# A change to a kernel

A Trainium2 kernel in Tile. Each change is traced through the code before it is run; then its result is given, and at the end why.

## The inputs

From the reference program:

~~~python
D_MODEL = 1024
BATCH = 1
SEQ = 512
DEPTH = 1
GRID_W = 64
CTX_LEN = 256
N_Q_HEADS = 8
N_KV_HEADS = 2
HEAD_DIM = 64
GROUP = N_Q_HEADS // N_KV_HEADS
ATTN_DIM = N_Q_HEADS * HEAD_DIM
KV_DIM = N_KV_HEADS * HEAD_DIM
CONV_DIM = D_MODEL - ATTN_DIM
MIX_DIM = ATTN_DIM + CONV_DIM
CONV_K = 3
OFF_K = ATTN_DIM
OFF_V = OFF_K + KV_DIM
OFF_B = OFF_V + KV_DIM
OFF_C = OFF_B + CONV_DIM
OFF_U = OFF_C + CONV_DIM
MIX_IN_DIM = OFF_U + CONV_DIM
D_FF = 2816
N_MOD = 9
ROPE_THETA = 10000.0
Q_BLOCK = 128
ATTN_SCALE = HEAD_DIM ** -0.5
EPS = 1e-6
D_MIX = D_MODEL
RET_HEADS = 4
RET_WIDTH = D_MIX // 2
RET_DK = RET_WIDTH // RET_HEADS
RET_DV = RET_WIDTH // RET_HEADS
GLA_HEADS = 4
GLA_WIDTH = D_MIX - RET_WIDTH
GLA_DV = GLA_WIDTH // GLA_HEADS
GLA_DK = GLA_DV // 2
GLA_RANK = 16
GLA_GATE_NORM = 16.0
CHUNK = 64
ROPE_BASE = 10000.0
N_KEYS = 128
N_EXPERTS = N_KEYS * N_KEYS
PEER_HEADS = 8
PEER_TOPK = 16
PEER_DQ = 256
PEER_BLOCK = 128
N_MOD_2 = 6
IN_COLS = sum(IN_SIZES)
def setup_inputs(seed=0):
    out = dict(first_inputs(seed))
    for name, value in second_inputs(seed + 1).items():
        if name != "x":
            out[name + "_2"] = value
    return out
def setup_inputs(seed=0):
    import zlib
    import numpy as np
    out = dict(_drawn_inputs(seed))
    spreads = {}
    factors = {'norm_ffn1': 4.836,
     'q_norm': 8.0,
     'k_norm': 8.0,
     'attn_out_norm': 3.888,
     'conv_out_norm': 3.896,
     'norm_ffn2': 5.283,
     'norm1_w_2': 5.11,
     'norm2_w_2': 4.561,
     'gla_gk_bias_f_2': 7.121,
     'gla_gk_bias_b_2': 7.716,
     'norm_f_w_2': 2.837}
    for name, (base, spread) in spreads.items():
        noise = np.random.default_rng([zlib.crc32(name.encode()), seed]).standard_normal(out[name].shape)
        drawn = base * np.exp(spread * noise) if base else spread * noise
        out[name] = __import__('jax').numpy.asarray(drawn.astype(out[name].dtype))
    for name, factor in factors.items():
        out[name] = (out[name] * factor).astype(out[name].dtype)
    return out
~~~

## The kernel

This version passes the check below. Parts that the changes do not touch are left out, as marked.

~~~python
from contextlib import ExitStack
import numpy as np
import concourse.bass as bass
import concourse.tile as tile
from concourse import mybir
F32 = mybir.dt.float32
F16 = mybir.dt.float16
U32 = mybir.dt.uint32
I32 = mybir.dt.int32
AF = mybir.ActivationFunctionType
ALU = mybir.AluOpType
AX = mybir.AxisListType.X
MUL, ADD, SUB = ALU.mult, ALU.add, ALU.subtract
P = 128
D = 1024
KT = 8
T = 512
NT = 4
TC = 256
# ... lines 20 to 23 left out
WS = 64.0
AS = 0.125
US = 4.0
# ... lines 27 to 34 stand in the diff
    j = np.arange(P)[:, None]
    i = np.arange(P)[None, :]
    f = np.float32
# ... lines 38 to 51 left out
    row, col = (t // 64).astype(f), (t % 64).astype(f)
# ... lines 53 to 66 left out
class Rot:
    def __init__(self, items):
        self.items, self.i = items, 0
    def __call__(self):
        r = self.items[self.i % len(self.items)]
        self.i += 1
        return r
# ... lines 74 to 81 left out
    def f(self, *shape, at=0):
        n = int(np.prod(shape))
        assert at + n <= self.n
        return shp(self.ap[:, at:at + n], shape)
    def h(self, *shape, at=0):
        n = int(np.prod(shape))
        assert at % 2 == 0 and n % 2 == 0 and at + n <= 2 * self.n
        return shp(self.ap[:, at // 2:(at + n) // 2].bitcast(F16), shape)
# ... lines 90 to 93 left out
def build(tc, A, cst, coff, out, stop=None, dbg=None):
# ... lines 95 to 98 left out
    psp = es.enter_context(tc.tile_pool(name="psp", bufs=1, space=bass.MemoryType.PSUM))
    drp = es.enter_context(tc.tile_pool(name="drp", bufs=1, space=bass.MemoryType.DRAM))
    es.enter_context(tc.manual_schedule())
    es.enter_context(nc.allow_non_contiguous_dma(reason="strided weight tiles"))
    V, S, G, PE, SP = nc.vector, nc.scalar, nc.gpsimd, nc.tensor, nc.sync
    arena = sb.tile([P, NARENA], F32, name="arena")
    holes = [(0, NARENA)]
    def al(n, top=False):
        n = -(-n // 8) * 8
        for i in (range(len(holes) - 1, -1, -1) if top else range(len(holes))):
            o, m = holes[i]
            if m >= n:
                if top:
                    holes[i] = (o, m - n)
                    b = Buf(arena[:, o + m - n:o + m], o + m - n, n)
                else:
                    holes[i] = (o + n, m - n)
                    b = Buf(arena[:, o:o + n], o, n)
                if holes[i][1] == 0:
                    holes.pop(i)
                return b
        raise MemoryError(f"arena: {n} wanted, {holes}")
    def fr(*bs):
        for b in bs:
            holes.append((b.off, b.n))
        holes.sort()
        i = 0
        while i + 1 < len(holes):
            if holes[i][0] + holes[i][1] == holes[i + 1][0]:
                holes[i] = (holes[i][0], holes[i][1] + holes[i + 1][1])
                holes.pop(i + 1)
            else:
                i += 1
    def room(n):
        return any(m >= n for _, m in holes)
    banks = [psp.tile([P, 512], F32, name=f"bank{i}") for i in range(8)]
    def checkpoint(name, ap):
        if dbg is not None and name in dbg:
            n = ap.shape[1:]
            o = dbg[name][:ap.shape[0], :int(np.prod(n))]
            if len(n) > 1:
                o = shp(o, tuple(n))
            G.dma_start(o, ap)
        if stop == name:
            raise Stop
    def mm(o, l, r, start=True, stop=True):
        PE.matmul(o, l, r, start=start, stop=stop)
    def tr(o, i):
        PE.transpose(o, i, (ident if i.dtype == F32 else ident16)[:i.shape[0], :i.shape[0]])
    def mm3(o, ws, xs, first=True, last=True):
        n = len(ws)
        for k in range(n):
            (wh, wl), (xh, xl) = ws[k], xs[k]
            mm(o, wh, xh, first and k == 0, False)
            mm(o, wh, xl, False, False)
            mm(o, wl, xh, False, last and k == n - 1)
    def act(o, i, f=AF.Copy, **kw):
        S.activation(o, i, f, **kw)
# ... lines 157 to 163 left out
    def stt(o, a, s, b, op0, op1):
        V.scalar_tensor_tensor(o, a, s, b, op0=op0, op1=op1)
    def tt(o, a, b, op, e=None):
        (e or V).tensor_tensor(o, a, b, op=op)
    def tsc(o, a, s, op, s2=None, op2=None, e=None):
        if op2 is None:
            (e or V).tensor_scalar(o, a, s, None, op0=op)
        else:
            (e or V).tensor_scalar(o, a, s, s2, op0=op, op1=op2)
    W4 = {k: v[0] for k, v in A.items() if len(v.shape) == 4}
    W = {k: (v[0] if len(v.shape) == 3 and v.shape[0] == 1 else v) for k, v in A.items()}
    def cdma(o, key, eng=None):
        a, n = coff[key]
        (eng or S).dma_start(o, cst[:, a:a + n])
    NSTG, NSPL = 2, 5
    stg_free = [al(2048) for _ in range(NSTG)]
    raw_free = []
    spl_free = [al(2048) for _ in range(NSPL)]
    q_load, q_raw, q_split = [], [], []
    staged, ready = {}, {}
    def pump_load():
        while q_load and stg_free:
            key, fn = q_load.pop(0)
            staged[key] = stg_free.pop(0)
            fn(staged[key])
            q_split.append(key)
    def pump_raw():
        while q_raw and raw_free:
            key, fn = q_raw.pop(0)
# ... lines 193 to 212 stand in the diff
            before = len(ready)
            pump_split(1)
            assert len(ready) > before, (key, q_split[:3], len(spl_free), len(stg_free), list(staged))
        return ready[key]
# ... lines 217 to 222 left out
    def done(key):
        spl_free.append(ready.pop(key))
    def ring(lst, n, size=2048):
        while len(lst) > n:
            fr(lst.pop())
        while len(lst) < n:
            lst.append(al(size))
    def wload(key, w, r0, nk, c0, ncol, scale=WS):
        src = w[r0:r0 + nk * P, c0:c0 + ncol].rearrange("(k p) c -> p k c", p=P)
        info[key] = (nk * ncol, scale)
        q_load.append((key, lambda b: SP.dma_start(b.f(nk, ncol), src)))
    def rload(key, eng):
        kind, c, h = key
        src = W["w_ada" if kind == "ada" else "w_mod_2"][512 * h:512 * h + 512, 512 * c:512 * c + 512]
        q_raw.append((key, lambda b: eng.dma_start(b.f(4, 512), src.rearrange("(k p) c -> p k c", p=P))))
    def wk(b, nk, ncol, c0, n=P):
        h, l = b.h(nk, ncol), b.h(nk, ncol, at=2048)
        return [(h[:, k, c0:c0 + n], l[:, k, c0:c0 + n]) for k in range(nk)]
    small = lambda n: al(n).f(n)
    ident, ones, iota = small(P), small(P), small(P)
    ident16 = al(64).h(P)
    vec, mods, mods2, sc, eps, mcol = small(256), small(144), small(96), small(32), small(8)[:, 0:1], small(64)
    rst = al(768).f(768)
    tmpb = [al(512) for _ in range(3)]
    tmps = [b.f(512) for b in tmpb]
    tmp = Rot(tmps)
    m3 = mods.rearrange("p (n j) -> p n j", j=2)
    m23 = mods2.rearrange("p (n j) -> p n j", j=2)
    mcv = mcol.rearrange("p (a k) -> p a k", k=8)
# ... lines 252 to 255 left out
    def vrow(t, name, ap, n):
        S.dma_start(rows[t][r[t]:r[t] + n, :], ap)
        vi[name] = 128 * t + r[t]
        r[t] += n
    r8 = lambda ap: ap.rearrange("(r p) -> r p", p=P)
# ... lines 261 to 274 left out
    for ch in range(11):
# ... lines 276 to 288 left out
    vrow(1, "b_mod", r8b(A["b_mod_2"]), 48)
    vrow(1, "final_norm", r8(A["final_norm"]), 8)
    vrow(1, "norm1", r8b(A["norm1_w_2"]), 8)
# ... lines 292 to 297 stand in the diff
    V.memset(eps, EPS)
    V.tensor_copy(ident16, ident)
    for t in range(2):
        tr(banks[t][:, 0:P], rows[t])
        V.tensor_copy(vec[:, P * t:P * t + P], banks[t][:, 0:P])
    col = lambda name, n=0: vec[:, vi[name] + n:vi[name] + n + 1]
# ... lines 304 to 306 left out
    XA, XB, XC = slice(0, 256), slice(256, 512), slice(512, 768)
    def ssq(r_, src, first):
        if first:
            act(r_, src, AF.Square)
        else:
            t = tmp()[:, :src.shape[-1]]
            act(t, src, AF.Square)
            tt(r_, r_, t, ADD)
    def rstd(r_, n, bank):
        b = bank[:, :r_.shape[-1]]
        mm(b, ones, r_)
        act(r_, b, AF.Sqrt, bias=eps, scale=1.0 / n)
        V.reciprocal(r_, r_)
    def split(src, hi, lo, add=0.0):
        if isinstance(add, float):
            act(hi, src)
            tt(lo, src, hi, SUB)
        else:
            act(hi, src, AF.Identity, bias=add)
            stt(lo, src, add, hi, ADD, SUB)
# ... lines 327 to 329 left out
        late = None
# ... lines 331 to 341 left out
        for _ in modnorm_g(*args):
# ... lines 343 to 345 left out
    def step(g, n=1):
        for _ in range(n):
            if next(g, 1):
                return
    def drain(g):
        for _ in g:
            pass
# ... lines 353 to 358 left out
    def hpair(b, n):
        return b.h(KT, n), b.h(KT, n, at=KT * n)
    hk = lambda h, cs=slice(None): [(h[0][:, k, cs], h[1][:, k, cs]) for k in range(h[0].shape[1])]
    b_x, b_c = al(4096), al(2048)
    xT, cT = b_x.f(KT, T), b_c.f(KT, TC)
    bk = Rot(banks)
    def to_features(tok, dst, bk=bk):
# ... lines 366 to 371 left out
    for hh, cs in ((0, XA), (1, XB)):
# ... lines 373 to 384 left out
        kind, c, h = key
# ... lines 386 to 398 left out
        m, bias = mods_of(kind)
# ... lines 400 to 416 left out
        b, b2 = banks[2 * n], banks[2 * n + 1]
# ... lines 418 to 441 left out
    for key in items[:36]:
# ... lines 443 to 445 left out
    b_h, b_hc = al(4096), al(2048)
    hx, hc = hpair(b_h, T), hpair(b_hc, TC)
    coef(0, "norm_ffn1", m3, 1, 0)
    coef(1, "norm_ffn1", m3, 1, 1)
    for cs in (XA, XB):
        drain(modnorm_x(cs, 0, m3, 0, 0))
# ... lines 452 to 469 left out
        for ch in range(11):
# ... lines 471 to 501 left out
    def ffn_out(tag, acts, ctx, gx, gc, hook, post, more=None, stat=None):
# ... lines 503 to 531 left out
        for i, cs in enumerate(([XC] if ctx else []) + [XA, XB]):
# ... lines 533 to 543 left out
        fr(*acts)
    acts = ffn("f1", True, mhook)
    coef(0, "norm_mix", m3, 4, 0)
# ... lines 547 to 554 stand in the diff
    for n in range(8):
        for hh in range(2):
            wload(("f2o", n, hh), W["w_ffn2_out"], 11 * P * hh, 11, P * n, P)
    for ch in (2, 3, 4, 5, 0, 1, 6, 7, "lr", 9, 8, 10, 11, 12, 13):
# ... lines 559 to 564 left out
    def mix_norm(cs):
# ... lines 566 to 569 left out
        else:
            drain(modnorm_x(cs, 0, m3, 3, 0))
# ... lines 572 to 589 left out
    IW = 1.0 / WS
    ring(spl_free, len(spl_free) + 2)
    fr(b_c)
    b_h2 = al(4096)
    h2 = hpair(b_h2, T)
# ... lines 595 to 602 stand in the diff
    cdma(b_rp.f(128, at=128), "sin1", SP)
# ... lines 604 to 617 stand in the diff
        mm3(b[:, 0:256], tok(hc, a), mixw[2])
        act(b_kc.f(2, 128)[:, a], b[:, 0:128], scale=IW)
        put_v(a, b[:, 128:256])
    rstd(rst[:, XB], D, banks[7])
    mix_norm(XB)
    for ch in range(2):
# ... lines 624 to 736 stand in the diff
        q = qT[:, h, P * a:P * a + P]
        n, s_ = nm(), spair()
        for j in range(2):
# ... lines 740 to 749 left out
    def ptrans(a, h, p):
        pt = ptr_().h(6, 2, P)
        for j in range(2):
# ... lines 753 to 755 left out
            src = b[:, 0:384].rearrange("p (s t) -> p s t", s=3)
            hi = pt[:, 3 * j:3 * j + 3, 0]
# ... lines 758 to 760 left out
    def pv(a, h, pt):
        o = obk[:, 64 * h:64 * h + 64]
        g = h // 4
        for st in range(6):
            mm(o, pt[:, st, 0], vv[:, st, g, 0], st == 0, False)
            mm(o, pt[:, st, 0], vv[:, st, g, 1], False, False)
            mm(o, pt[:, st, 1], vv[:, st, g, 0], False, st == 5)
        if h == 7:
# ... lines 769 to 836 stand in the diff
    ring(raw_free, 2)
    for key in items:
        rload(key, G)
    pump_raw()
    b_hc, b_c, b_ct = al(2048), al(2048), al(2048)
    hc, cT, ctok = hpair(b_hc, TC), b_c.f(KT, TC), b_ct.f(2, D)
    SP.dma_start(ctok, A["ctx_2"][0].rearrange("(a p) d -> p a d", p=P))
    def mid():
        rstd(rst[:, XB], D, banks[7])
        drain(modnorm_x(XB, 0, m3, 6, 0))
# ... lines 847 to 869 left out
    b_kc, b_cn, b_T, b_gu, b_r2, b_M, b_Q = al(8), al(512), al(768), al(512), al(512), al(512), al(1024)
# ... lines 871 to 884 left out
    cdma(b_r2.f(256, at=256), "sin2", SP)
# ... lines 886 to 929 left out
        r_ = r12[:, cs]
# ... lines 931 to 934 left out
    def norm2x(cs):
        drain(modnorm_g(xT[:, :, cs], r12[:, cs], 0, m23, 0, 0, hx[0][:, :, cs], hx[1][:, :, cs]))
# ... lines 937 to 948 left out
    pb, tb, sb_ = Rot(banks[0:3]), Rot(banks[3:5]), Rot(banks[5:7])
# ... lines 950 to 966 left out
    def to_act(dst, scale=IW, f=AF.Copy):
# ... lines 968 to 971 left out
        cb, sn = (t_[:, a:a + 1].to_broadcast([P, 4, 64]) for t_ in (cos2, sin2))
# ... lines 973 to 985 left out
    b_ro = [al(256) for _ in range(3)]
    b_kT, b_qT = al(2048), al(2048)
    kT, qT = b_kT.f(4, T), b_qT.f(4, T)
    drain(tokproj("rk", hc, range(2), to_act(rkc, IW * RKS)))
# ... lines 990 to 993 left out
    for a, _ in enumerate(tokproj("rk", hx, range(NT), to_act(rk, IW * RKS))):
# ... lines 995 to 1000 left out
    drain(tokproj("rv", hc, range(2), to_act(rvc)))
# ... lines 1002 to 1008 left out
    for a, _ in enumerate(tokproj("rv", hx, range(NT), to_act(rv))):
# ... lines 1010 to 1020 left out
    drain(fx)
# ... lines 1022 to 1046 left out
    rs_ = ret_states()
    for a, _ in enumerate(tokproj("rq", hx, range(NT), to_act(rq))):
# ... lines 1049 to 1055 left out
    for a, _ in enumerate(tokproj("rg", hx, range(NT), to_act(rg, IW, AF.Silu))):
# ... lines 1057 to 1059 left out
    drain(rs_)
# ... lines 1061 to 1095 left out
    drain(gkp)
# ... lines 1097 to 1104 left out
        ef, st = e.f(512), rst[:, 512 + 4 * c:516 + 4 * c]
# ... lines 1106 to 1108 left out
        V.tensor_reduce(st, ev, axis=AX, op=ADD)
        act(st, st, AF.Sqrt, bias=eps, scale=1.0 / P)
# ... lines 1111 to 1152 left out
    for _ in tokproj("gk", hx, range(NT), to_act(gk)):
# ... lines 1154 to 1163 left out
    drain(rc)
# ... lines 1165 to 1233 left out
    for i, _ in enumerate(tokproj("gv", hc, range(2), to_act(gvc))):
        gk_T(i)
    for i, _ in enumerate(tokproj("gv", hx, range(NT), to_act(gv))):
# ... lines 1237 to 1248 left out
    for _ in tokproj("gg", hx, range(NT), to_act(gg, IW, AF.Silu)):
        step(gs)
    units_done("gg")
    drain(gs)
# ... lines 1253 to 1257 left out
    X = [b.f(2, 2, P) for b in b_X[:2]]
# ... lines 1259 to 1262 left out
        cs = slice(P * c, P * c + P)
# ... lines 1264 to 1321 left out
    drain(gc_)
# ... lines 1323 to 1347 left out
    drain(na)
# ... lines 1349 to 1360 left out
    T0, ND, NB = P + EX, T - P - EX, (T - P - EX) // 32
    NE, GE = P, 8
    NGR = NE // GE
    ring(spl_free, 2)
    b_DT = [al(1024) for _ in range(2)]
    b_dn = [al(1024) for _ in range(2)]
    sscr = drp.tile([NPRE - NRES, P, ND], F32, name="sscr")
# ... lines 1368 to 1375 stand in the diff
        if e < NE:
            SP.dma_start(b_dn[e % 2].f(D), W["peer_down_2"][P * e:P * e + P, :])
            se[0] += 1
    def s_tr():
# ... lines 1380 to 1385 stand in the diff
        for i in range(2):
            b = trp()
            for k in range(4):
# ... lines 1389 to 1394 stand in the diff
    def s_lo():
        while trb:
            pe, dl, b, bv, dh = trb.pop(0)
# ... lines 1398 to 1402 left out
    def s_mm(half):
# ... lines 1404 to 1406 left out
        if half == 0:
            sb_now[0] = sbk()
        b, ks_ = sb_now[0], range(4 * half, 4 * half + 4)
        mm3(b[:, 0:ND], [(dh[:, k], dl[:, k]) for k in ks_], [Xd[k] for k in ks_], half == 0, half == 1)
# ... lines 1411 to 1424 stand in the diff
    act(negi, ident, scale=-IW)
    def sp(n=1):
        for _ in range(n):
            if se[2] < NPRE:
                pieces[se[3] % 4]()
                se[3] += 1
    for _ in range(2):
# ... lines 1432 to 1441 left out
        for half in range(2):
# ... lines 1443 to 1466 left out
    def bg(n):
        while n and bgq:
            g_ = bgq[0]
            if next(g_, 1):
# ... lines 1471 to 1477 stand in the diff
    for h in range(8):
        w = need(("wq", h))
        qs = b_q[0].f(2, T)
# ... lines 1481 to 1521 left out
    for gr in range(NGR):
# ... lines 1523 to 1551 left out
    for m_, c_ in ((8.0, 8.0), (5.0, 14.0), (3.0, 22.0), (1.0, 38.0)):
# ... lines 1553 to 1556 left out
    V.tensor_reduce(mx, ts_, axis=AX, op=ADD)
# ... lines 1558 to 1564 left out
    ix = [b_ix.ap[:, 0:P].bitcast(I32), b_ix.ap[:, P:P + EX].bitcast(I32)]
# ... lines 1566 to 1604 left out
    def gates(a, hook):
        hk_ = b_hk[a % 2].h(4, P)
        for q0_ in range(EX // 4 if a == 1 else 0, 32, 2):
# ... lines 1608 to 1617 left out
            for q, oh, gh in two:
# ... lines 1619 to 1622 left out
                t_ = P * a + 4 * q - T0
# ... lines 1624 to 1626 left out
    b_acc, b_ac, b_gx = [al(D), al(D)], al(P + EX), al(EX)
    b_row = [al(D) for _ in range(3)]
    ac = [b_ac.f(P), b_ac.f(EX, at=P)]
    def spread():
        for s_ in range(NS):
# ... lines 1632 to 1634 left out
    def acc_init(g_):
        for q in range(2):
            b = gbk()
            for k in range(4):
                for i in range(2):
                    x_ = hx[i][:, 4 * q + k, 0:P] if g_ == 0 else hx1.h(2, KT, P)[:, i, 4 * q + k]
# ... lines 1641 to 1658 stand in the diff
                act(c_, c_, AF.Gelu)
                tt(c_, c_, gw[:, 0].rearrange("p k h -> p (k h)") if g_ == 0 else b_gx.f(EX), MUL)
# ... lines 1661 to 1667 stand in the diff
    V.tensor_reduce(fold, ident.rearrange("p (s t) -> p t s", t=EX), axis=AX, op=ADD)
    fetch = gen_fetch()
    nf = [0]
    def fetch_to(n):
        while nf[0] < n:
            step(fetch)
            nf[0] += 1
    gcnt = [0]
# ... lines 1676 to 1685 stand in the diff
    spread()
    gates(1, ghook)
    gates_flush()
# ... lines 1689 to 1693 left out
    for a in (2, 3):
        decode(a)
        if a == 3:
            fr(b_i, b_eq, b_if, b_ij, *b_pf)
            ring(spl_free, 8 - len(ready), 1024)
# ... lines 1699 to 1705 stand in the diff
        if gr < NGR:
            SP.dma_start(b_Gt[hf].f(NB, 4, 32),
                         gscr[:, :, GE * gr + 4 * hf:GE * gr + 4 * hf + 4, :].rearrange("b p i t -> p b i t"))
    def s_back(e):
        if NRES <= e < NPRE and e not in sg:
            sg[e] = al(ND, top=True)
            SP.dma_start(sg[e].f(ND), sscr[e - NRES])
# ... lines 1713 to 1718 stand in the diff
        t = tmp()[:, 0:ND]
        stt(t.rearrange("p (b t) -> p b t", t=32), sg[e].f(NB, 32), GS, gt, MUL, MUL)
        wt[e] = (sg[e].h(ND), sg[e].h(ND, at=ND))
        act(wt[e][0], t)
        wlo.append((wt[e][1], t, wt[e][0]))
        if e % 4 == 3:
            load_gates(e // GE + 1, e // 4 % 2)
    wlo = []
# ... lines 1727 to 1737 stand in the diff
        w_lo()
        sp(1)
        pump_split(1)
    w_lo()
    lo_pe[0] = False
    while se[2] < NPRE:
# ... lines 1744 to 1752 stand in the diff
                us = [need(("up", gr, k // 2, i)) for i in range(2)]
            b = gbk()
            ws = []
            for e in range(GE):
                u = us[e // 4]
                ws.append([u.h(4, 256, at=at)[:, e % 4, P * (k % 2):P * (k % 2) + P] for at in (0, 1024)])
            mm3(b[:, 0:ND], ws, [wt[GE * gr + e] for e in range(GE)])
            if k % 2:
# ... lines 1761 to 1813 stand in the diff
        "w_ffn2_out", "final_norm", "c_2", "ctx_2", "c_ctx_2", "w_mod_2", "b_mod_2", "norm1_w_2", "norm2_w_2", "w_in_2",
        "ret_decay_f_2", "ret_decay_b_2", "gla_gk_up_f_2", "gla_gk_bias_f_2", "gla_gk_up_b_2", "gla_gk_bias_b_2",
        "w_out_2", "peer_w_q_2", "peer_k1_2", "peer_k2_2", "peer_down_2", "peer_up_2", "norm_f_w_2"]
# ... lines 1817 to 1833 left out
~~~

## The check

Each version is built for the chip and then run in the instruction-level simulator with its race detector on. The run must end, and the outputs must be finite and agree with the reference within bounds. A version can fail by a data race, a semaphore race, a deadlock, NaN or inf, wrong values, a read of memory that it has not written, or a refusal by the build. The simulator fills memory that was never written with NaN and refuses most reads of bytes that still belong to an earlier tile. Tile gives a tile its slot at its first write; tiles of one tag take their slots in the order in which the code first writes them, while other ready work may be reordered; a deadlock over slots is found when the kernel is built.

## Change 1, to the kernel above

~~~diff
--- before.py
+++ after.py
@@ -27,8 +27,11 @@
 GS = 16.0
 GW = 32768.0
 EX = 32
-NPRE, NRES, LEAD = 54, 2, 14
-NTR = 12
+NPRE, NRES, LEAD = 48, 2, 14
+TAIL = 8
+NSPM = 4
+NUP, NROW = 8, 6
+NTR, GF = 12, 42
 PRE = (4, 2, 2)
 def constants():
     c = {}
@@ -193,20 +196,35 @@
             staged[key] = raw_free.pop(0)
             fn(staged[key])
     info = {}
+    half = []
+    def pump_hi():
+        pump_load()
+        if not (q_split and spl_free):
+            return False
+        key = q_split.pop(0)
+        b, s = staged.pop(key), spl_free.pop(0)
+        m, sc_ = info[key]
+        hi, lo = s.h(m), s.h(m, at=s.n)
+        for c in range(0, m, 1024):
+            c = slice(c, min(c + 1024, m))
+            act(hi[:, c], b.f(m)[:, c], scale=sc_)
+            half.append((lo[:, c], b.f(m)[:, c], sc_, hi[:, c], MUL, SUB))
+        half.append((key, b, s))
+        return True
+    def pump_lo():
+        while half:
+            x_ = half.pop(0)
+            if len(x_) > 3:
+                stt(*x_)
+            else:
+                key, b, ready[key] = x_
+                stg_free.append(b)
+                pump_load()
     def pump_split(n=99):
         pump_load()
-        while q_split and spl_free and n > 0:
-            key = q_split.pop(0)
-            b, s = staged.pop(key), spl_free.pop(0)
-            m, sc_ = info[key]
-            hi, lo = s.h(m), s.h(m, at=s.n)
-            for c in range(0, m, 1024):
-                e = min(c + 1024, m)
-                act(hi[:, c:e], b.f(m)[:, c:e], scale=sc_)
-                stt(lo[:, c:e], b.f(m)[:, c:e], sc_, hi[:, c:e], MUL, SUB)
-            ready[key] = s
-            stg_free.append(b)
-            pump_load()
+        while n > 0 and (half or (q_split and spl_free)):
+            half or pump_hi()
+            pump_lo()
             n -= 1
     def need(key):
         while key not in ready:
@@ -292,6 +310,7 @@
     vrow(1, "norm2", r8b(A["norm2_w_2"]), 8)
     vrow(1, "attn_out", r8b(A["attn_out_norm"]), 4)
     vrow(1, "conv_out", r8b(A["conv_out_norm"]), 4)
+    vrow(1, "norm_f", r8(A["norm_f_w_2"]), 8)
     vrow(1, "conv_w", A["conv_w"][0].rearrange("c (r p) -> (c r) p", p=P), 12)
     cdma(iota, "iota")
     V.memset(ones, 1.0)
@@ -547,8 +566,9 @@
     coef(1, "norm_mix", m3, 4, 1)
     for ch in (2, 0, 1, 5, 7, 6, 8, 3, 4):
         wload(("mix", ch), W["w_mix_in"], 0, KT, 256 * ch, 256)
-    for n in range(4):
-        wload(("mixo", n), W["w_mix_out"], 0, KT, 256 * n, 256)
+    for t in range(2):
+        for n in range(2):
+            wload(("mixo", 1 - t, n), W["w_mix_out"], 512 - 512 * t, 4, 512 * n, 512)
     for ch in range(11):
         for g in range(2):
             wload(("f2", ch, g), W["w_ffn2_in"], 0, KT, DFF * g + 256 * ch, 256)
@@ -595,8 +615,8 @@
     b_qT, b_kT, b_v = al(8 * 256), al(2 * 2 * 384), al(6 * 128)
     qT, kT, vv = b_qT.h(8, T), b_kT.h(2, 2, 768), b_v.h(6, 2, 2, 64)
     b_qk = [al(640) for _ in range(NT)]
-    b_kc, b_ro, b_t1, b_t2 = al(256), al(640), al(640), al(640)
-    b_q2, b_k2, b_sm = [al(512) for _ in range(2)], [al(256) for _ in range(3)], al(96)
+    b_kc, b_ro, b_t1, b_t2 = al(256), al(512), al(640), al(512)
+    b_q2, b_k2, b_sm = [al(512) for _ in range(2)], [al(256) for _ in range(2)], al(64)
     b_rp = al(256 + 128)
     cos1, sin1, g2 = b_rp.f(NT, 32), b_rp.f(NT, 32, at=128), b_rp.f(2, 64, at=256)
     cdma(b_rp.f(128), "cos1", SP)
@@ -604,14 +624,60 @@
     SP.dma_start(g2[:, 0, :], A["q_norm"].to_broadcast([P, 64]))
     SP.dma_start(g2[:, 1, :], A["k_norm"].to_broadcast([P, 64]))
     tsc(g2[:, 0, :], g2[:, 0, :], 0.125, MUL)
-    tbk = Rot(banks[0:4])
-    gbk = Rot(banks[4:6])
-    rbk = Rot(banks[6:8])
+    tbk, rbk, gbk = Rot(banks[0:4]), Rot(banks[4:6]), Rot(banks[7:8])
     tok = lambda h, a: [(x_[:, P * a:P * a + P], y_[:, P * a:P * a + P]) for x_, y_ in hk(h)]
     def put_v(st, src):
         vs = src.rearrange("p (g d) -> p g d", g=2)
         act(vv[:, st, :, 0, :], vs, scale=IW)
         stt(vv[:, st, :, 1, :], vs, IW, vv[:, st, :, 0, :], MUL, SUB)
+    gq = lambda i, n: g2[:, i:i + 1, :].to_broadcast([P, n, 64])
+    ss = b_sm.f(6, 10)
+    def hstat(x, n, r_):
+        t = b_t1.f(n, 64)
+        act(t, x, AF.Square)
+        V.tensor_reduce(r_, t, axis=AX, op=ADD)
+        act(r_, r_, AF.Sqrt, bias=eps, scale=1.0 / 64)
+        V.reciprocal(r_, r_)
+    def hscale(x, n, r_, i):
+        tt(x, x, r_.unsqueeze(2).to_broadcast([P, n, 64]), MUL)
+        tt(x, x, gq(i, n), MUL, G if i else V)
+    def rope1(x, n, a):
+        x01, ro = x.rearrange("p h (f t) -> p h f t", t=2), b_ro.f(8, 32, 2)[:, 0:n]
+        r1, r2 = b_t1.f(n, 32), b_t2.f(2, 8, 32)[:, :, 0:n]
+        cb, sb_ = (t_[:, a:a + 1].to_broadcast([P, n, 32]) for t_ in (cos1, sin1))
+        for i, (ca, cc, op) in enumerate(((cb, sb_, SUB), (sb_, cb, ADD))):
+            tt(r2[:, i], x01[:, :, :, 1], cc, MUL, G)
+            tt(r1, x01[:, :, :, 0], ca, MUL)
+            tt(ro[:, :, :, i], r1, r2[:, i], op)
+        return b_ro.f(8, 64)[:, 0:n]
+    def put_k(st, src):
+        k2 = b_k2[st % 2].h(2, 2, 2, 64)
+        act(k2[:, :, 0, 0, :], src)
+        tt(k2[:, :, 1, 0, :], src, k2[:, :, 0, 0, :], SUB)
+        G.tensor_copy(k2[:, :, :, 1, :], k2[:, :, :, 0, :])
+    def tr_k(st):
+        k2, b = b_k2[st % 2].h(2, 2, 2, 64), rbk().bitcast(F16)
+        for g in range(2):
+            for i in range(2):
+                tr(b[:, P * (2 * g + i):P * (2 * g + i) + P], k2[:, g, i].rearrange("p a b -> p (a b)"))
+        V.tensor_copy(kT[:, :, :, P * st:P * st + P], b[:, 0:512].rearrange("p (g i t) -> p g i t", g=2, i=2))
+    def k_heads(a):
+        x = b_qk[a].f(10, 64)
+        hstat(x, 10, ss[:, a])
+        hscale(x[:, 8:10], 2, ss[:, a, 8:10], 1)
+        put_k(2 + a, rope1(x[:, 8:10], 2, a))
+    def q_heads(a):
+        x = b_qk[a].f(10, 64)[:, 0:8]
+        hscale(x, 8, ss[:, a, 0:8], 0)
+        rf = rope1(x, 8, a)
+        q2 = b_q2[a % 2].h(8, 2, 64)
+        act(q2[:, :, 0, :], rf)
+        tt(q2[:, :, 1, :], rf, q2[:, :, 0, :], SUB)
+    def tr_q(a):
+        q2, b = b_q2[a % 2].h(8, 2, 64), rbk().bitcast(F16)
+        for h in range(8):
+            tr(b[:, P * h:P * h + P], q2[:, h].rearrange("p a b -> p (a b)"))
+        act(qT[:, :, P * a:P * a + P], b.rearrange("p (h t) -> p h t", h=8))
     mixw = {2: wk(need(("mix", 2)), KT, 256, 0, 256)}
     for a in range(2):
         b = tbk()
@@ -624,113 +690,84 @@
         mixw[ch] = wk(need(("mix", ch)), KT, 256, 0, 256)
     for a in range(NT):
         b, b2 = tbk(), tbk()
+        mm3(b2[:, 0:256], tok(hx, a), mixw[2])
         mm3(b[:, 0:256], tok(hx, a), mixw[0])
         mm3(b[:, 256:512], tok(hx, a), mixw[1])
-        mm3(b2[:, 0:256], tok(hx, a), mixw[2])
-        act(b_qk[a].f(640)[:, 0:512], b, scale=IW)
         act(b_qk[a].f(640)[:, 512:640], b2[:, 0:128], scale=IW)
         put_v(2 + a, b2[:, 128:256])
+        act(b_qk[a].f(640)[:, 0:512], b, scale=IW)
+        if a == 0:
+            hstat(b_kc.f(4, 64), 4, ss[:, 4, 0:4])
+            hscale(b_kc.f(4, 64), 4, ss[:, 4, 0:4], 1)
+            for i in range(2):
+                put_k(i, b_kc.f(2, 2, 64)[:, i])
+        if a == 1:
+            for i in range(2):
+                tr_k(i)
+        if a > 1:
+            tr_k(a)
+        if a == 3:
+            q_heads(0)
+        k_heads(a)
         pump_split(1)
     for ch in range(3):
         done(("mix", ch))
-    fr(b_hc)
-    def hnorm(x, n, ss):
-        t = b_t1.f(n, 64)
-        act(t, x, AF.Square)
-        V.tensor_reduce(ss, t, axis=AX, op=ADD)
-        act(ss, ss, AF.Sqrt, bias=eps, scale=1.0 / 64)
-        V.reciprocal(ss, ss)
-        tt(x, x, ss.unsqueeze(2).to_broadcast([P, n, 64]), MUL)
-    gq = lambda i, n: g2[:, i:i + 1, :].to_broadcast([P, n, 64])
-    trq = []
-    def put_k(st, n, src):
-        k2 = b_k2[st % 3].h(2, 2, 2, 64)
-        act(k2[:, :, 0, 0, :], src)
-        tt(k2[:, :, 1, 0, :], src, k2[:, :, 0, 0, :], SUB)
-        G.tensor_copy(k2[:, :, :, 1, :], k2[:, :, :, 0, :])
-        trq.append(lambda: tr_k(st, k2))
-    def tr_k(st, k2):
-        b = rbk().bitcast(F16)
-        for g in range(2):
-            for i in range(2):
-                tr(b[:, P * (2 * g + i):P * (2 * g + i) + P], k2[:, g, i].rearrange("p a b -> p (a b)"))
-        V.tensor_copy(kT[:, :, :, P * st:P * st + P], b[:, 0:512].rearrange("p (g i t) -> p g i t", g=2, i=2))
-    def ctx_keys():
-        hnorm(b_kc.f(4, 64), 4, b_sm.f(4, at=48))
-        kc = b_kc.f(2, 2, 64)
-        tt(b_kc.f(4, 64), b_kc.f(4, 64), gq(1, 4), MUL, G)
-        for a in range(2):
-            put_k(a, 2, kc[:, a])
-    def heads(a):
-        x = b_qk[a].f(10, 64)
-        hnorm(x, 10, b_sm.f(10, at=12 * a))
-        tt(x[:, 0:8], x[:, 0:8], gq(0, 8), MUL)
-        tt(x[:, 8:10], x[:, 8:10], gq(1, 2), MUL, G)
-        x01 = b_qk[a].f(10, 32, 2)
-        ro, r1, r2 = b_ro.f(10, 32, 2), b_t1.f(10, 32), b_t2.f(2, 10, 32)
-        cb, sb_ = (t_[:, a:a + 1].to_broadcast([P, 10, 32]) for t_ in (cos1, sin1))
-        for i, (ca, cc, op) in enumerate(((cb, sb_, SUB), (sb_, cb, ADD))):
-            tt(r2[:, i], x01[:, :, :, 1], cc, MUL, G)
-            tt(r1, x01[:, :, :, 0], ca, MUL)
-            tt(ro[:, :, :, i], r1, r2[:, i], op)
-        rf = b_ro.f(10, 64)
-        put_k(2 + a, 1, rf[:, 8:10])
-        q2 = b_q2[a % 2].h(8, 2, 64)
-        act(q2[:, :, 0, :], rf[:, 0:8])
-        tt(q2[:, :, 1, :], rf[:, 0:8], q2[:, :, 0, :], SUB)
-        trq.append(lambda: tr_q(a, q2))
-    def tr_q(a, q2):
-        b = rbk().bitcast(F16)
-        for h in range(8):
-            tr(b[:, P * h:P * h + P], q2[:, h].rearrange("p a b -> p (a b)"))
-        act(qT[:, :, P * a:P * a + P], b.rearrange("p (h t) -> p h t", h=8))
+    ring(spl_free, max(0, NSPM - len(ready)))
+    fr(b_hc, b_kc)
     b_gc, b_cu, b_sc = al(2 * 512), al(4 * 514), al(2048)
     cu, scn = b_cu.f(4, 514), b_sc.f(4, T)
     V.memset(cu[:, :, 0:1], 0.0)
     V.memset(cu[:, :, 513:514], 0.0)
-    i = 0
-    for kind, ch in (("c", 5), ("u", 7), ("c", 6), ("u", 8), ("b", 3), ("b", 4)):
-        w = need(("mix", ch))
-        for q in range(2):
-            b = gbk()
-            mm3(b, wk(w, KT, 256, P * q), hk(hx))
-            n = 2 * ((ch - 3) % 2) + q
-            if kind == "c":
-                act(b_gc.f(2, 512)[:, q], b, scale=IW)
-            elif kind == "u":
-                stt(cu[:, n, 1:513], b, IW, b_gc.f(2, 512)[:, q], MUL, MUL)
-                act(scn[:, n], cu[:, n, 1:513], scale=col("conv_w", 4 + n))
-                stt(scn[:, n], cu[:, n, 0:512], col("conv_w", n), scn[:, n], MUL, ADD)
-                stt(scn[:, n], cu[:, n, 2:514], col("conv_w", 8 + n), scn[:, n], MUL, ADD)
-            else:
-                stt(scn[:, n], b, IW, scn[:, n], MUL, MUL)
-                ssq(rst[:, 0:512], scn[:, n], n == 0)
-            while trq:
-                trq.pop(0)()
-            if i == 0:
-                ctx_keys()
-            elif i % 2 and i < 8:
-                heads(i // 2)
-            i += 1
-        done(("mix", ch))
-        pump_split(1)
-    fr(b_h, *b_qk, b_kc, b_ro, b_t1, b_t2, *b_q2, *b_k2, b_sm, b_rp, b_gc, b_cu)
-    checkpoint("sc", b_sc.f(2048))
-    rstd(rst[:, 0:512], 512, gbk())
-    def conv_norm(k):
-        t = tmp()
-        stt(t, scn[:, k, :], col("conv_out", k), rst[:, 0:512], MUL, MUL)
-        split(t, h2[0][:, 4 + k], h2[1][:, 4 + k])
+    tsc(mcv[:, 2, :], m3[:, 40:48, 0], IW, MUL)
+    def gemms():
+        for kind, ch in (("c", 5), ("u", 7), ("c", 6), ("u", 8), ("b", 3), ("b", 4)):
+            w = need(("mix", ch))
+            for q in range(2):
+                b, w_, x_ = gbk(), wk(w, KT, 256, P * q), hk(hx)
+                mm3(b, w_[0:4], x_[0:4], True, False)
+                yield
+                mm3(b, w_[4:8], x_[4:8], False, True)
+                n = 2 * ((ch - 3) % 2) + q
+                if kind == "c":
+                    act(b_gc.f(2, 512)[:, q], b, scale=IW)
+                elif kind == "u":
+                    stt(cu[:, n, 1:513], b, IW, b_gc.f(2, 512)[:, q], MUL, MUL)
+                    act(scn[:, n], cu[:, n, 1:513], scale=col("conv_w", 4 + n))
+                    stt(scn[:, n], cu[:, n, 0:512], col("conv_w", n), scn[:, n], MUL, ADD)
+                    stt(scn[:, n], cu[:, n, 2:514], col("conv_w", 8 + n), scn[:, n], MUL, ADD)
+                else:
+                    stt(scn[:, n], b, IW, scn[:, n], MUL, MUL)
+                    ssq(rst[:, 0:512], scn[:, n], n == 0)
+                if q:
+                    done(("mix", ch))
+                    pump_split(1)
+                yield
+        rstd(rst[:, 0:512], 512, gbk())
+        for k in range(4):
+            t = tmp()
+            stt(t, scn[:, k, :], col("conv_out", k), rst[:, 0:512], MUL, MUL)
+            split(t, h2[0][:, 4 + k], h2[1][:, 4 + k])
+            if k == 1:
+                yield
+        yield
+        for n in range(KT):
+            b, w = gbk(), wk(need(("mixo", 1, n // 4)), 4, 512, P * (n % 4))
+            mm3(b, w, hk(h2)[4:8])
+            stt(xT[:, n], b, mcv[:, 2, n:n + 1], xT[:, n], MUL, ADD)
+            if n % 4 == 3:
+                done(("mixo", 1, n // 4))
+                pump_split(1)
+            yield
     b_su, b_gr = al(192), al(512)
     grow = b_gr.f(512)
     SP.dma_start(grow, A["attn_out_norm"].to_broadcast([P, 512]))
     sums, nm = b_su.f(NT, 8, 2), Rot([b_su.f(8, at=64 + 8 * i) for i in range(4)])
     ss4, rs = b_su.f(8, at=96), b_su.f(NT, 8, at=104)
-    b_at = [al(512) for _ in range(NT)]
+    b_at = b_qk
     b_p = [al(768) for _ in range(4)]
     b_pt = [al(768) for _ in range(3)]
     pr, ptr_ = Rot(b_p), Rot(b_pt)
-    spair, pbk = Rot([(banks[0], banks[1]), (banks[2], banks[3])]), Rot(banks[4:6])
+    spair, pbk = Rot([(banks[0], banks[1]), (banks[2], banks[3])]), rbk
     obk = banks[6]
     def scores(a, h):
         g = h // 4
@@ -769,68 +806,79 @@
             tt(rs[:, a], sums[:, a, :, 0], sums[:, a, :, 1], ADD)
             V.reciprocal(rs[:, a], rs[:, a])
             tt(b_at[a].f(8, 64), obk.rearrange("p (h d) -> p h d", h=8), rs[:, a].unsqueeze(2).to_broadcast([P, 8, 64]), MUL)
-    def attn_norm(a):
-        at = b_at[a].f(512)
-        st = ss4[:, a:a + 1]
-        act(b_p[a % 4].f(512), at, AF.Square, accum_out=st)
+    def attn_norm(tiles):
+        for a in tiles:
+            act(b_p[a % 4].f(512), b_at[a].f(512), AF.Square, accum_out=ss4[:, a:a + 1])
+        st = ss4[:, tiles[0]:tiles[-1] + 1]
         act(st, st, AF.Sqrt, bias=eps, scale=1.0 / 512)
         V.reciprocal(st, st)
-        stt(at, at, st, grow, MUL, MUL)
-        b = pbk()
-        for k in range(4):
-            tr(b[:, P * k:P * k + P], at[:, P * k:P * k + P])
-        split(b.rearrange("p (k t) -> p k t", k=4), h2[0][:, 0:4, P * a:P * a + P], h2[1][:, 0:4, P * a:P * a + P])
-    tsc(mcv[:, 2, :], m3[:, 40:48, 0], IW, MUL)
-    def proj(tag, n, cs, src, gate, b):
-        w = wk(need((tag, n // 2)), KT, 256, P * (n % 2))
+        for a in tiles:
+            at = b_at[a].f(512)
+            stt(at, at, ss4[:, a:a + 1], grow, MUL, MUL)
+            b = pbk()
+            for k in range(4):
+                tr(b[:, P * k:P * k + P], at[:, P * k:P * k + P])
+            split(b.rearrange("p (k t) -> p k t", k=4), h2[0][:, 0:4, P * a:P * a + P], h2[1][:, 0:4, P * a:P * a + P])
+    def proj(n, cs, b):
+        w = wk(need(("mixo", 0, n // 4)), 4, 512, P * (n % 4))
         o = b[:, 0:256]
-        mm3(o, w, hk(src, cs))
-        stt(xT[:, n, cs], o, gate[:, n:n + 1], xT[:, n, cs], MUL, ADD)
+        mm3(o, w, hk(h2, cs)[0:4])
+        stt(xT[:, n, cs], o, mcv[:, 2, n:n + 1], xT[:, n, cs], MUL, ADD)
         ssq(rst[:, cs], xT[:, n, cs], n == 0)
+    gm = gemms()
+    step(gm)
+    tr_k(5)
+    step(gm)
+    tr_q(0)
     q0, q1, q2_ = [], [], []
     for i in range(8 * NT + 3):
         if i < 8 * NT:
             q0.append(scores(i // 8, i % 8))
+        step(gm)
         if q0 and (len(q0) > 1 or i >= 8 * NT):
             q1.append(expo(*q0.pop(0)))
+        if i < 24 and i % 8 == 1:
+            q_heads(1 + i // 8)
+        if i < 24 and i % 8 == 6:
+            tr_q(1 + i // 8)
         if q1 and (len(q1) > 2 or i >= 8 * NT):
             q2_.append(ptrans(*q1.pop(0)))
         if q2_ and (len(q2_) > 1 or i >= 8 * NT):
             pv(*q2_.pop(0))
-        if 1 <= i <= 4:
-            conv_norm(i - 1)
-        if i == 20:
-            attn_norm(0)
-            attn_norm(1)
-        if i >= 26 and i <= 30:
-            proj("mixo", i - 26, XA, h2, mcv[:, 2, :], banks[7])
+        if i == 24:
+            attn_norm([0, 1])
+    drain(gm)
+    pa_ = 0
     while q1 or q2_:
         if q1:
             q2_.append(ptrans(*q1.pop(0)))
         pv(*q2_.pop(0))
-    attn_norm(2)
-    attn_norm(3)
+        proj(pa_, XA, banks[7])
+        pa_ += 1
+    attn_norm([2, 3])
+    checkpoint("sc", b_sc.f(2048))
     checkpoint("mx", h2[0])
+    fr(b_ro, b_t1, b_t2, *b_q2, *b_k2, b_sm, b_rp, b_gc, b_cu)
+    ring(spl_free, 6 - len(ready))
     mbk = Rot([banks[7], banks[0], banks[1]])
-    for n in range(5, 8):
-        proj("mixo", n, XA, h2, mcv[:, 2, :], mbk())
+    for n in range(pa_, 8):
+        proj(n, XA, mbk())
     coef(0, "norm_ffn2", m3, 7, 0)
-    b_h = al(4096)
-    hx = hpair(b_h, T)
     na = None
     for n in range(8):
-        proj("mixo", n, XB, h2, mcv[:, 2, :], mbk())
+        proj(n, XB, mbk())
         if n == 0:
             rstd(rst[:, XA], D, banks[4])
             na = modnorm_x(XA, 0, m3, 6, 0)
         step(na, 2)
-        if n % 2:
-            done(("mixo", n // 2))
-            if n > 4:
-                pump_split(1)
+        if n % 4 == 3:
+            done(("mixo", 0, n // 4))
+        if n > 4:
+            pump_split(1)
     drain(na)
     checkpoint("x2", b_x.f(4096))
     fr(b_h2, b_sc, b_su, b_gr, *b_at, *b_p, *b_pt, b_qT, b_kT, b_v)
+    ring(spl_free, 7 - len(ready))
     hxk = hk(hx)
     b_m1 = al(512)
     macc = [b_m1.f(512)]
@@ -1368,8 +1416,8 @@
     b_sp = [al(ND) for _ in range(3)]
     sg, se, trb = {}, [0, 0, 0, 0], []
     Xd = [(h_[:, T0:], l_[:, T0:]) for h_, l_ in hxk]
-    trp = Rot(banks[0:3])
-    sbk = Rot(banks[3:5])
+    trp = Rot(banks[0:2])
+    sbk = Rot(banks[2:4])
     lo_pe = [False]
     def dn_load():
         e = se[0]
@@ -1380,6 +1428,7 @@
         e = se[1]
         se[1] += 1
         if e >= NE:
+            s_act()
             return
         dn, dt_ = b_dn[e % 2].f(D), b_DT[e % 2]
         dh, dl = dt_.h(KT, P), dt_.h(KT, P, at=1024)
@@ -1389,6 +1438,8 @@
                 d_ = dn[:, P * (4 * i + k):P * (4 * i + k) + P]
                 PE.matmul(b[:, P * k:P * k + P], d_, ident, start=k == 0, stop=k == 3, is_transpose=True)
             bv = b.rearrange("p (k e) -> p k e", k=4)
+            if i == 0:
+                s_act()
             act(dh[:, 4 * i:4 * i + 4], bv, scale=WS)
             trb.append((lo_pe[0], dl[:, 4 * i:4 * i + 4], b, bv, dh[:, 4 * i:4 * i + 4]))
         dn_load()
@@ -1411,14 +1462,18 @@
         if half == 0:
             return
         se[2] += 1
-        if NRES <= e < NPRE:
-            o = b_sp[e % 3].f(ND)
-            act(o, b[:, 0:ND], AF.Gelu, scale=IW)
-            S.dma_start(sscr[e - NRES], o)
-        else:
-            sg[e] = al(ND, top=True)
-            act(sg[e].f(ND), b[:, 0:ND], AF.Gelu, scale=IW)
-    sb_now = [None]
+        s_pend.append((e, b))
+    def s_act():
+        while s_pend:
+            e, b = s_pend.pop(0)
+            if NRES <= e < NPRE:
+                o = b_sp[e % 3].f(ND)
+                act(o, b[:, 0:ND], AF.Gelu, scale=IW)
+                S.dma_start(sscr[e - NRES], o)
+            else:
+                sg[e] = al(ND, top=True)
+                act(sg[e].f(ND), b[:, 0:ND], AF.Gelu, scale=IW)
+    sb_now, s_pend = [None], []
     pieces = (s_tr, lambda: s_mm(0), s_lo, lambda: s_mm(1))
     b_ni = al(64)
     negi = b_ni.h(P)
@@ -1471,7 +1526,7 @@
                 bgq.remove(g_)
             else:
                 n -= 1
-    gbk = Rot(banks[5:8])
+    gbk = Rot(banks[4:8])
     def finish_h():
         rstd(rst[:, XB], D, banks[7])
         drain(modnorm_x(XB, 0, m23, 3, 0))
@@ -1641,18 +1696,17 @@
                     mm(b[:, P * k:P * k + P], x_, ident16, i == 0, i == 1)
             copy(b_acc[g_].f(D)[:, 512 * q:512 * q + 512], b)
     def gen_fetch():
-        nr = len(b_row)
         jobs_ = [(u, g_, j) for u in range(2) for g_ in range(2) for j in range((P, EX)[g_])]
-        def issue(n):
-            if n < len(jobs_):
-                u, g_, j = jobs_[n]
-                G.indirect_dma_start(out=b_row[n % nr].f(D), out_offset=None,
-                                     in_=W["peer_up_2" if u else "peer_down_2"],
-                                     in_offset=bass.IndirectOffsetOnAxis(ap=ix[g_][:, j:j + 1], axis=0))
-        for n in range(nr):
-            issue(n)
-        for n, (u, g_, j) in enumerate(jobs_):
-            row, acc, c_ = b_row[n % nr].f(D), b_acc[g_].f(D), ac[g_]
+        todo, held = list(jobs_), {}
+        for u, g_, j in jobs_:
+            while todo and b_row:
+                job = todo.pop(0)
+                held[job] = b_row.pop(0)
+                G.indirect_dma_start(out=held[job].f(D), out_offset=None,
+                                     in_=W["peer_up_2" if job[0] else "peer_down_2"],
+                                     in_offset=bass.IndirectOffsetOnAxis(ap=ix[job[1]][:, job[2]:job[2] + 1], axis=0))
+            b_ = held.pop((u, g_, j))
+            row, acc, c_ = b_.f(D), b_acc[g_].f(D), ac[g_]
             if u == 0:
                 V.scalar_tensor_tensor(row, row, 1.0, acc, op0=MUL, op1=MUL, accum_out=c_[:, j:j + 1])
             elif j == 0:
@@ -1661,7 +1715,7 @@
                 tsc(acc, row, c_[:, 0:1], MUL)
             else:
                 stt(acc, row, c_[:, j:j + 1], acc, MUL, ADD)
-            issue(n + nr)
+            b_row.append(b_)
             yield
     b_fo = al(EX)
     fold = b_fo.f(EX)
@@ -1676,10 +1730,11 @@
     def ghook():
         gcnt[0] += 1
         sp(2 if gcnt[0] % 8 else 3)
-        if gcnt[0] > 4 and gcnt[0] % 2:
+        pump_lo()
+        if 4 < gcnt[0] < GF:
             fetch_to(nf[0] + 1)
-        elif len(ready) < 8:
-            pump_split(1)
+        if gcnt[0] % 3 == 0:
+            pump_hi()
     decode(0)
     acc_init(0)
     decode(1)
@@ -1699,7 +1754,8 @@
         gates(a, ghook)
         gates_flush()
     fr(*b_Gs, *b_oh, *b_hk, b_i4)
-    ring(spl_free, 10 - len(ready), 1024)
+    ring(spl_free, NUP - len(ready), 1024)
+    b_row.extend(al(D) for _ in range(NROW - 3))
     b_Gt = [al(4 * ND) for _ in range(2)]
     wt = {}
     def load_gates(gr, hf):
@@ -1713,6 +1769,8 @@
     def w_hi(e):
         if e >= NE:
             return
+        if e not in sg:
+            s_act()
         s_back(e)
         s_back(e + GE)
         gt = b_Gt[e // 4 % 2].f(NB, 4, 32)[:, :, e % 4, :]
@@ -1727,11 +1785,15 @@
     def w_lo():
         if wlo:
             tt(*wlo.pop(0), SUB)
+    for n in range(NTR):
+        sp()
+        pump_lo()
+        if n % 3 == 1:
+            pump_hi()
     load_gates(0, 0)
-    load_gates(0, 1)
     for e in range(GE):
         s_back(e)
-    sp(NTR)
+    load_gates(0, 1)
     w_hi(0)
     for e in range(1, GE):
         w_hi(e)
@@ -1744,9 +1806,58 @@
         sp()
     n0, ntot = nf[0], 2 * (P + EX)
     nst = NGR * KT
-    wts = [1 if st < NPRE - GE - LEAD or st > NE - GE - LEAD else 2.6 for st in range(nst - 3)] + [0] * 3
+    wts = [1 if st < NPRE - GE - LEAD or st > NE - GE - LEAD else 3.4 for st in range(nst - TAIL)] + [0] * TAIL
     plan = [n0 + round((ntot - n0) * sum(wts[:st + 1]) / sum(wts)) for st in range(nst)]
+    tbanks = [(banks[2 * i], banks[2 * i + 1]) for i in (0, 0, 1, 2)]
+    def tail_k(k, cs):
+        x_ = xT[:, k, cs]
+        ssq(rst[:, cs], x_, k == 0)
+        act(x_, x_, scale=col("norm_f", k))
+    def tail_T(k, a):
+        tr(tbanks[a][k // 4][:, P * (k % 4):P * (k % 4) + P], xT[:, k, P * a:P * a + P])
+    def tail_out(tiles):
+        b, rs_ = gbk(), rst[:, 512:516]
+        for a in tiles:
+            mm(b[:, a:a + 1], rst[:, P * a:P * a + P], ones[:, 0:1])
+        rs_ = rs_[:, tiles[0]:tiles[-1] + 1]
+        act(rs_, b[:, tiles[0]:tiles[-1] + 1], AF.Sqrt, bias=eps, scale=1.0 / D)
+        V.reciprocal(rs_, rs_)
+        for n, a in enumerate(tiles):
+            for i in range(2):
+                o, s_ = b_ot[a].f(2, 512)[:, i], rs_[:, n:n + 1]
+                if i:
+                    act(o, tbanks[a][i], scale=s_)
+                else:
+                    tsc(o, tbanks[a][i], s_, MUL)
+                (S if i else SP).dma_start(out[0, P * a:P * a + P, 512 * i:512 * i + 512], o)
+    def tail_fetched():
+        act(rst[:, 520:521], eps, AF.Sqrt)
+        r_, late = rst[:, 0:T0], None
+        for k in range(KT):
+            b = banks[k % 4]
+            x_, t = xT[:, k, 0:T0], r_ if k == 0 else tmp()[:, 0:T0]
+            tr(b[:, 0:P], b_acc[0].f(D)[:, P * k:P * k + P])
+            mm(b[:, P:T0], b_acc[1].f(D)[:, P * k:P * k + P], fold)
+            stt(x_, b[:, 0:T0], m23[:, 40 + k, 0:1], x_, MUL, ADD)
+            if late is not None:
+                tt(r_, r_, late, ADD)
+            late = t if k else None
+            act(t, x_, AF.Square)
+            act(x_, x_, scale=col("norm_f", k))
+            if k % 4 == 3:
+                yield
+        tt(r_, r_, late, ADD)
+        yield
+        for k in range(KT):
+            tail_T(k, 0)
+        yield
+        tail_out([0])
+        yield
     for gr in range(NGR):
+        if gr == NGR - 1:
+            gbk = Rot(banks[6:8])
+            b_ot = [al(D) for _ in range(NT)]
+            tf = tail_fetched()
         for k in range(KT):
             st = gr * KT + k
             if k % 2 == 0:
@@ -1761,53 +1872,37 @@
                 for i in range(2):
                     done(("up", gr, k // 2, i))
             go_ = se[2] < min(NE, GE * (gr + 1) + k + LEAD)
+            f_ = iter(range(nf[0], plan[st]))
+            some = lambda: next(f_, None) is not None and fetch_to(nf[0] + 1)
             if go_:
                 s_tr()
                 s_mm(0)
+                some()
                 s_lo()
             stt(xT[:, k, T0:], b[:, 0:ND], g2c[:, k:k + 1], xT[:, k, T0:], MUL, ADD)
             if go_:
+                some()
                 s_mm(1)
             w_hi(GE * (gr + 1) + k)
+            some()
+            w_lo()
+            pump_hi()
+            some()
+            pump_lo()
             fetch_to(plan[st])
-            w_lo()
-            pump_split(1)
+            if gr == NGR - 1:
+                tail_k(k, slice(T0, T))
+                if st >= nst - TAIL:
+                    step(fetch)
+                    step(tf)
+                if k > 4:
+                    for a in range(1, NT):
+                        for q in ((0, 1, 2, 3, 4) if k == 5 else (k - 1,)):
+                            tail_T(q, a)
         fr(*[sg.pop(GE * gr + e) for e in range(GE)])
-    fetch_to(ntot)
-    step(fetch)
-    for g_, nt_ in ((0, P), (1, EX)):
-        for q in range(2):
-            b = banks[2 * g_ + q]
-            for k in range(4):
-                kk = 4 * q + k
-                a_ = b_acc[g_].f(D)[:, P * kk:P * kk + P]
-                if g_ == 0:
-                    tr(b[:, P * k:P * k + P], a_)
-                else:
-                    mm(b[:, EX * k:EX * k + EX], a_, fold)
-            for k in range(4):
-                kk = 4 * q + k
-                o = xT[:, kk, P * g_:P * g_ + nt_]
-                stt(o, b[:, nt_ * k:nt_ * k + nt_], m23[:, 40 + kk, 0:1], o, MUL, ADD)
-    fr(b_h, *b_DT, *b_dn, *b_Gt, *b_row, *b_acc, *b_sp)
-    checkpoint("x6", b_x.f(4096))
-    b_gn = al(D)
-    S.dma_start(b_gn.f(D), A["norm_f_w_2"].unsqueeze(0).to_broadcast([P, D]))
-    b_ot = [al(D) for _ in range(2)]
-    for a in range(NT):
-        o = b_ot[a % 2].f(D)
-        st = rst[:, 4 * a:4 * a + 4]
-        pr = [banks[4 * (a % 2)], banks[4 * (a % 2) + 1]]
-        for i in range(2):
-            for k in range(4):
-                tr(pr[i][:, P * k:P * k + P], xT[:, 4 * i + k, P * a:P * a + P])
-            act(o[:, 512 * i:512 * i + 512], pr[i], AF.Square, accum_out=st[:, i:i + 1])
-        tt(st[:, 0:1], st[:, 0:1], st[:, 1:2], ADD)
-        act(st[:, 0:1], st[:, 0:1], AF.Sqrt, bias=eps, scale=1.0 / D)
-        V.reciprocal(st[:, 0:1], st[:, 0:1])
-        for i in range(2):
-            stt(o[:, 512 * i:512 * i + 512], pr[i], st[:, 0:1], b_gn.f(D)[:, 512 * i:512 * i + 512], MUL, MUL)
-        SP.dma_start(out[0, P * a:P * a + P, :], o)
+    for a in range(1, NT):
+        tail_T(KT - 1, a)
+    tail_out([1, 2, 3])
     es.close()
 _INS = ["x", "c", "ctx", "c_ctx", "w_ada", "b_ada", "norm_ffn1", "w_ffn1_in", "w_ffn1_out", "norm_mix", "w_mix_in",
         "q_norm", "k_norm", "conv_w", "attn_out_norm", "conv_out_norm", "w_mix_out", "norm_ffn2", "w_ffn2_in",
~~~

### Trace

1. Hunks in order.
- Constants: NPRE 54 to 48; TAIL, NSPM, NUP, NROW and GF are added.
- `pump_split` is cut into `pump_hi`/`pump_lo` with the list `half`.
- A `norm_f` row is added in rows tile 1.
- `mixo` weights become four blocks of 4 by 512, keyed `(mixo, 1-t, n)`.
- Mixer buffers: `b_ro`, `b_t2` go to 512, `b_k2` from three to two buffers, `b_sm` to 64. Banks become tbk 0-3, rbk 4-5, gbk 7.
- Head helpers are rewritten as `k_heads`, `q_heads`, `put_k`, `tr_k`, `tr_q`.
- The QKV loop calls `k_heads`, `put_k`, `tr_k` and `q_heads(0)` inline, and the convolution becomes the generator `gemms`.
- `b_at = b_qk`; `attn_norm` takes tile lists; `proj` uses half of K.
- Expert scores: trp on banks 0-1, sbk on 2-3, gbk on 4-7; activation is deferred through `s_pend`.
- Fetch uses a growing `b_row`; the final phase becomes a tail interleaved with the last group.

2. `pump_hi`/`pump_lo`. `pump_hi` pops a key and a split buffer, issues the hi parts on the scalar engine, and queues tuples of six for `stt` plus one of three. `pump_lo` empties `half`: a tuple of six runs `stt(*x_)`, whose arguments (o, a, s, b, op0, op1) match, and the tuple of three sets `ready` and returns the stage. For m = 2048 the chunks are 0:1024 and 1024:2048, and lo sits at `at=s.n` = 2048 halves, as `wk` expects. `need` calls `pump_split(1)`, which finishes one key whether or not `half` was filled. Contents agree.

3. Does anything rebind `half`? `def s_mm(half)` is a parameter and harmless. A line `for half in range(2):` stands among left-out lines, and whether it sits inside a nested function is not visible. If it were in `build` itself, `half.pop` would meet an int. Undecided, so no weight rests on it.

4. `mixo`. For t=0 the key is (1, n), rows 512..1023, the convolution features; `gemms` uses `hk(h2)[4:8]`, which `split(... h2[0][:, 4 + k] ...)` fills first. For t=1 the key is (0, n), rows 0..511, used with `hk(h2,cs)[0:4]`, the attention half. Four K tiles times 512 is 2048 columns, fitting one stage. `c0 = P*(n%4)` stays under 512. The halves pair correctly.

5. Sizes of the new head buffers. `ss = b_sm.f(6,10)` is 60 of 64. `rope1`: `b_ro.f(8,32,2)` is 512 and `b_t2.f(2,8,32)` is 512; `b_t1.f(10,64)` is 640 of 640. Gpsimd operands here are all in SBUF. All fit.

6. `b_at = b_qk`. Does attention output overwrite queries that are still needed? `q_heads(0)` runs in the QKV loop; `q_heads(1..3)` are issued at i = 1, 9, 17. `pv` trails scores by about four trips, so tile 0 writes `b_at[0]` near i = 11 and tile 1 near i = 19, after `q_heads(1)`. Tiles 2 and 3 come still later. The reads precede the overwrites.

7. Keys: which `put_k` and `tr_k` calls occur? `put_k(st)` writes `b_k2[st % 2]`, and `tr_k(st)` reads the same index and writes `kT[:, :, :, P*st:P*st+P]`.
- a=0: `put_k(0)` fills buffer 0, `put_k(1)` fills buffer 1; then `k_heads(0)` runs `put_k(2 + a)` = `put_k(2)`, writing buffer 0 again.
- a=1: `tr_k(0)` reads buffer 0, `tr_k(1)` reads buffer 1; `k_heads(1)` is `put_k(3)`, buffer 1.
- a=2: `if a > 1: tr_k(a)` is `tr_k(2)`, buffer 0; `k_heads(2)` is `put_k(4)`, buffer 0.
- a=3: `tr_k(3)`, buffer 1; `q_heads(0)`; `k_heads(3)` is `put_k(5)`, buffer 1.
- After the loop: `tr_k(5)`, buffer 1.

8. First consequence. At a=1, `tr_k(0)` reads buffer 0 after `put_k(2)` replaced its contents. Program order defines the dependencies, so the transposes faithfully read the wrong block: key columns 0..127 (first context block) receive the roped keys of image tile 0. Values in `vv[:, 0]` are still those of context block 0. The old code had three buffers with `b_k2[st % 3]` and emptied `trq` after each GEMM.

9. Second consequence. Is `tr_k(4)` issued anywhere? The calls printed are `tr_k(i)` for i = 0, 1, `tr_k(a)` for a = 2, 3, and `tr_k(5)`. The only left-out lines nearby lie in `scores`, `expo` and `ptrans`, unchanged code from a version whose `tr_k` calls went through the deleted `trq`. So columns 512..639 of `kT` are never written, and image tile 2's keys are lost. Yet `pv` runs `for st in range(6)`, using all six blocks.

10. What do those bytes hold? `b_kT` is a slice of `arena`, one tile allocated once, so the refusal for bytes of an earlier tile does not apply. The slice comes after the FFN activations and `b_c` are freed, so bytes left by earlier work are likely there; if they were fp16 pairs they are finite, if they were fp32 bits read as fp16 some would decode as NaN, and if untouched they are NaN. The allocator's exact hole depends on unseen sizes. Step 8 alone produces finite wrong scores in every head and query.

11. Remaining places. `s_pend`: `s_mm(1)` appends (e, b), and `s_act` runs in the next `s_tr`, before two more scores turn over the two-bank rotation, and `w_hi` calls it if `e not in sg`. `tail_T` uses banks 0-5 in the last group, with gbk moved to 6-7; go_ needs `se[2] < NE`, and LEAD 14 lets scores finish before that group. `b_row` is extended after the gates, and `held` is keyed per unique (u, g_, j). `tail_out` multiplies squares by `ones[:,0:1]`, giving per-token sums. These read consistently.

12. Weighing. The key-block fault is certain on every schedule: block 0 holds foreign keys and block 4 stale bytes. Nothing orders itself wrongly, so no race is expected. Forecast: the run ends with finite but wrong values, with NaN from the unwritten key columns the next possibility, and a read of never-written memory after that.

Verdict before the run: it gives wrong values (chance of passing: 4 in 100).

### Result

The version produced NaN or inf.

~~~text
NonfiniteError: arena_65 has 252 nan elements, 0.5126953125%
~~~

## Trying a fix

Steps 7 to 10 hold this fault. The 252 NaN at 0.5126953125% imply 49152 elements, 128 by 384: likely a key operand in `arena_65` covering unwritten block 4. Repair needs `tr_k(4)`, and `tr_k(0)` before `put_k(2)`; reordering avoids step 7's reuse without a third buffer.

~~~diff
--- before.py
+++ after.py
@@ -702,5 +702,4 @@
             for i in range(2):
                 put_k(i, b_kc.f(2, 2, 64)[:, i])
-        if a == 1:
             for i in range(2):
                 tr_k(i)
@@ -828,4 +827,5 @@
     gm = gemms()
     step(gm)
+    tr_k(4)
     tr_k(5)
     step(gm)
~~~

Each split key buffer is now transposed before its next `put_k`: 0 and 1 before 2, 2 before 4, 3 before 5, with 4 and 5 after the loop. All 768 columns of `kT` are written before the first scores. No allocation changes, and the extra transpose only turns `rbk` once more. The remaining risk is a fault later in the changed attention, expert or tail code that the NaN hid; those read consistently. Chance of passing: 80 in 100.

The patched version passed the check.

The run confirms that the two edits together remove the NaN; neither hunk was tested alone, and the patched version was not run on a chip. The patch cures both missing write and early reuse. Matching 128 by 384 to a key operand guesses at left-out lines of `scores`. Given up is some distance: `tr_k(0)` and `tr_k(1)` now directly follow their `put_k`, ahead of the next tile's matmuls. No further place to mend shows.

## Why change 1 failed

The rule comes from the code: `pv` uses all six blocks, so each needs its transpose before its buffer's next `put_k`. Before the change every `put_k` queued its own `tr_k` in `trq`. One block is 16384 elements, and never-written fill would make far more of them NaN, so stale float32 is likely. A chip would be harmed too: leftover bits and misplaced keys (not run).

The trace in hindsight. Step 9 found the missing `tr_k(4)`, and step 10 stated that some float32 bits read as float16 would decode as NaN. Step 12 went wrong: it ranked the misplaced keys of step 8 first, forecasting "finite but wrong values".

Misplaced keys raise no error when made; a value comparison needs a finished run. The unwritten block reaches the scores of query tile 0, far earlier. Of the three contents step 10 listed, leftover float32 bits read as float16 can give NaN, and only leftover float16 pairs would be finite. `b_kT` is an arena slice read through `.h`, while the arena is declared `F32`, so float32 leftovers deserved more weight. Their exact content at that offset was not printed.

Steps 7 and 8 count the buffers correctly.

To carry over. When a queue of deferred calls is unrolled into explicit calls, list every block index the consumer reads and match each to one producing call and its buffer reuse. If a block in a reinterpreted float16 arena slice is unwritten, rank NaN ahead of a value mismatch, unless the bytes left there are known to be finite when read as float16.
